# A change to a kernel

A Trainium2 kernel in raw Bass. Each change is traced through the code before it is run; then its result is given, and at the end why.

## The inputs

From the reference program:

~~~python
D_MODEL = 1024
BATCH = 1
SEQ = 256
DEPTH = 2
N_A_LAYERS = DEPTH // 2
N_B_LAYERS = DEPTH - N_A_LAYERS
EPS = 1e-6
PLE_DIM = 256
D_FF = ((8 * D_MODEL // 3 + 255) // 256) * 256
A_KEY_DIM = 128
A_HEADS = D_MODEL // A_KEY_DIM
A_VAL_DIM = D_MODEL // A_HEADS
A_WIDTH = A_HEADS * A_KEY_DIM
A_CHUNK = 64
B_HEADS = 16
B_NOPE = 128
B_ROPE = 64
B_VDIM = 128
B_Q_LORA = 512
B_KV_LORA = 256
Q_BLOCK = 128
ROPE_THETA = 10000.0
CHUNK = 64
NORM_EPS = 1e-6
SB_HEADS = 8
SB_HEAD_DIM = 64
SB_WIDTH = SB_HEADS * SB_HEAD_DIM
POOL_WINDOWS = (2, 4, 8, 16)
POOL_GROUPS = len(POOL_WINDOWS)
POOL_WIDTH = D_MODEL - SB_WIDTH
POOL_GROUP_DIM = POOL_WIDTH // POOL_GROUPS
EVEN_IN_WIDTH = 3 * SB_WIDTH + POOL_WIDTH
EVEN_MIX_WIDTH = SB_WIDTH + POOL_WIDTH
GLA_HEADS = 4
GLA_KEY_WIDTH = D_MODEL // 2
GLA_VALUE_WIDTH = D_MODEL
GLA_KEY_DIM = GLA_KEY_WIDTH // GLA_HEADS
GLA_VALUE_DIM = GLA_VALUE_WIDTH // GLA_HEADS
GLA_GATE_RANK = 16
GLA_TAU = 16.0
FFN_HIDDEN = 2816
CONV_WIDTH = 3
def setup_inputs(seed=0):
    out = dict(first_inputs(seed))
    for name, value in second_inputs(seed + 1).items():
        if name != "x":
            out[name + "_2"] = value
    return out
def setup_inputs(seed=0):
    import zlib
    import numpy as np
    out = dict(_drawn_inputs(seed))
    spreads = {}
    factors = {'a_out_gain': 3.8,
     'kv_norm_in': 8.0,
     'kv_latent_norm': 8.0,
     'b_q_norm': 8.0,
     'mix_norm_even_2': 3.008,
     'sb_q_gain_2': 8.0,
     'sb_k_gain_2': 8.0,
     'mix_norm_odd_2': 3.156,
     'gla_b_a_2': 8.0,
     'gla_o_gain_2': 6.632,
     'ffn_norm_2': 2.941,
     'ffn_conv_b_2': 5.959}
    for name, (base, spread) in spreads.items():
        noise = np.random.default_rng([zlib.crc32(name.encode()), seed]).standard_normal(out[name].shape)
        drawn = base * np.exp(spread * noise) if base else spread * noise
        out[name] = __import__('jax').numpy.asarray(drawn.astype(out[name].dtype))
    for name, factor in factors.items():
        out[name] = (out[name] * factor).astype(out[name].dtype)
    return out
~~~

## The kernel

This version passes the check below. Parts that the changes do not touch are left out, as marked.

~~~python
import numpy as np
from contextlib import ExitStack
import concourse.bass as bass
from concourse import mybir
F32 = mybir.dt.float32
F32R = mybir.dt.float32r
I32 = mybir.dt.int32
ALU = mybir.AluOpType
ACT = mybir.ActivationFunctionType
AX = mybir.AxisListType
P = 128
SEQ = 256
# ... lines 13 to 16 left out
NJ = FF // 256
# ... lines 18 to 39 left out
def segments(phases):
    segs = {}
    def add(name, n, per, T, tiles):
        segs[name] = Segment(name, n, per, T, tiles)
    def ffn(name, w_in, w_out):
        def up(j):
            return [(w_in, k, half * FF + (2 * j + n) * P) for half in range(2) for k in range(KD) for n in range(2)]
# ... lines 47 to 49 left out
        add(name + ".first", 1, *opening, lambda i: up(0))
        add(name + ".loop", NJ - 1, 3, 16, lambda i: up(i + 1) + down(i))
        add(name + ".last", 1, 1, 16, lambda i: down(NJ - 1))
    def mixer(name, n, proj, out, first, loop, last, opening=None):
        add(name + ".proj0", 1, *first, lambda i: (opening or proj)(0))
        add(name + ".proj1", 1, *first, lambda i: proj(1))
        add(name + ".loop", n - 2, *loop, lambda i: proj(i + 2) + out(i))
        add(name + ".out0", 1, *last, lambda i: out(n - 2))
        add(name + ".out1", 1, *last, lambda i: out(n - 1))
# ... lines 59 to 75 left out
    for ph in phases:
        kind, name = ph[0], ph[1]
        if kind in ("ffn", "conv"):
# ... lines 79 to 82 left out
        elif kind == "ple":
            add(name, 4, 3, 7, lambda i, w=ph[2]: [(f"ple_w_gate.{w}", k, (2 * i + n) * P) for k in range(KD) for n in range(2)]
                + [(f"ple_w_in.{w}", k, (2 * i + n) * P) for k in range(2) for n in range(2)])
        elif kind == "kv":
            add(name, 1, 3, 8, lambda i: [("kv_w_down", k, c) for k in range(KD) for c in (0, P, (256, 256))])
        elif kind == "dq":
            add(name, 1, 3, 11, lambda i: [("b_w_dq", k, n * P) for k in range(KD) for n in range(4)])
# ... lines 90 to 92 left out
        elif kind == "even":
            mixer(name, SB_PAIRS, even_proj,
                  lambda p: [("w_out_even_2", p + 4 * half, n * P) for half in range(2) for n in range(KD)],
                  (2, 16), (3, 16), (1, 16))
        elif kind == "odd":
            add(name + ".low", 1, 1, 8, lambda i: [("w_in_odd_2", k, ("pad16", 3072)) for k in range(KD)])
# ... lines 99 to 106 left out
PHASES = [
# ... lines 108 to 111 left out
    ("even", "even"), ("conv", "conv0", "ffn_w_up_2.0", "ffn_w_down_2.0"),
    ("odd", "odd"), ("conv", "conv1", "ffn_w_up_2.1", "ffn_w_down_2.1"),
]
NORM_OF = {"ffn0": ("norm_gains", 0), "hgrn": ("norm_gains", 8), "ffn1": ("norm_gains", 16), "ple0": ("norm_gains", 24),
# ... lines 116 to 118 left out
PARAMS = {}
for _name, _cols in (("norm_gains", 64), ("kv_norm_in", 8), ("kv_latent_norm", 2), ("b_q_norm", 4), ("final_norm", 8),
                     ("a_lb_logits", 16), ("a_out_gain", 1), ("mix_norm_even_2", 8), ("sb_q_gain_2", 1),
                     ("sb_k_gain_2", 1), ("pool_scale_2", 4), ("mix_norm_odd_2", 8), ("gla_b_a_2", 4),
                     ("gla_o_gain_2", 2), ("ffn_norm_2", 16), ("conv", 2 * 44 * 4)):
    PARAMS[_name] = (sum(c for _, c in PARAMS.values()), _cols)
N_PARAMS = sum(c for _, c in PARAMS.values())
CONSTS = {}
# ... lines 127 to 133 left out
def build(nc, weights, xT, pT, positions, params, pool_w, w_a2, consts, level_mask, out, phases=PHASES):
# ... lines 135 to 140 left out
    ffn_index = {ph[1]: n for n, ph in enumerate([q for q in phases if q[0] in ("ffn", "conv")])}
    ple_index = {ph[1]: n for n, ph in enumerate([q for q in phases if q[0] == "ple"])}
    conv_index = {ph[1]: n for n, ph in enumerate([q for q in phases if q[0] == "conv"])}
    acc_index = {ph[1]: n for n, ph in enumerate([q for q in phases if q[0] in ("ffn", "conv", "hgrn", "mla", "even", "odd")])}
    angles_in = phases[0][1] if phases[0][0] == "ffn" else None
    tables_from = 1 if angles_in else 0
    with ExitStack() as ctx:
        sems = {}
        def S(name):
            if name not in sems:
                sems[name] = ctx.enter_context(nc.semaphore(name))
            return sems[name]
        def sb(name, shape, dt=F32):
            return ctx.enter_context(nc.sbuf_tensor(name, shape, dt))
        def need(eng, name, value):
            if type(value) is int and value <= 0:
                return
            eng.wait_ge(S(name), value)
# ... lines 159 to 171 left out
        h_hi = sb("h_hi", [P, 2, SEQ], F32R)
        h_lo = sb("h_lo", [P, 2, SEQ], F32R)
        h_val = sb("h_val", [P, 2, SEQ])
# ... lines 175 to 177 left out
        work = sb("work", [P, 10880])
# ... lines 179 to 193 left out
        wk = ctx.enter_context(nc.psum_tensor("wk", [P, 4, 512], F32))
        def const(name, a=0, b=None):
            c0, n = CONSTS[name]
            return cst[:, c0 + a:c0 + (n if b is None else b)]
        def param(name, col=0, n=1):
            c0 = PARAMS[name][0]
            if type(col) is int:
                return par[:, c0 + col:c0 + col + n]
            return par[:, bass.ds(col + c0, n)]
# ... lines 203 to 212 left out
        def round_unit(act, seg, i, k):
            slot, turn = stream_at(seg, i, k)
            act.wait_ge(S(f"raw_landed{slot}"), turn * 16 + 16)
            need(act, "unit_used", seg.unit(i, k) - SLOTS + 1)
            nc.scalar.activation(w_hi[slot][:, 0:seg.T * P], raw[slot][:, 0:seg.T * P], ACT.Copy).then_inc(S("hi_ready"), 1)
# ... lines 218 to 256 left out
        def out_tiles(n_k):
            return [channel_tile(acc[:, n // 2, n % 2 * SEQ:n % 2 * SEQ + SEQ], h_hi[:, k, :], h_lo[:, k, :])
# ... lines 259 to 264 left out
        def pe_clear_acc(pe, name):
            pe.wait_ge(S("zero_ready"), 1)
            need(pe, "acc_read", 4 * acc_index[name])
            for b in range(4):
                nc.tensor.matmul(acc[:, b, :], zero[:, 0:P], zero[:, :], start=True, stop=False, skip_group_check=True)
        def dve_add_acc(v, name, factor, last_seg):
            def update(b):
# ... lines 272 to 275 left out
                ins = nc.vector.scalar_tensor_tensor(x[:, 2 * b:2 * b + 2, :], acc[:, b, :].rearrange("p (n t) -> p n t", n=2),
                                                     factor, x[:, 2 * b:2 * b + 2, :], ALU.mult, ALU.add)
                ins.then_inc(S("acc_read"), 1)
            return update
        def x_after(eng, n, pairs):
# ... lines 281 to 285 left out
            else:
                need(eng, "acc_read", 4 * acc_index[writers[-1][1]] + pairs)
        def x_ready(eng, name, pairs):
            x_after(eng, [ph[1] for ph in phases].index(name), pairs)
        def act_norm(act, name):
            nn = norm_index[name]
            gain, col = NORM_OF[name]
# ... lines 293 to 296 left out
            for k in range(KD):
                x_ready(act, name, k // 2 + 1)
                act_free_xhi(act, name)
                scale = both_gains[:, k:k + 1] if behind_final(name) else param(gain, col + k)
                nc.scalar.activation(x_hi[:, k, :], x[:, k, :], ACT.Copy, scale=scale).then_inc(S("xg_hi"), 1)
# ... lines 302 to 309 left out
            outputs = before[0] in ("ffn", "conv", "hgrn", "mla", "even", "odd")
            own = [s for s in segs.values() if s.name.split(".")[0] == before[1]]
            soon = phases[at][0] not in ("ffn", "conv")
# ... lines 313 to 324 left out
        fin_squares = work[:, 0:KD * SEQ].rearrange("p (k t) -> p k t", k=KD)
        fin_sum, fin_ln, fin_ln_2, fin_r1, fin_r1_sq, fin_ms, fin_r2 = (work[:, 8704 + ROWS * n:8704 + ROWS * n + ROWS] for n in range(7))
# ... lines 327 to 348 left out
        def dve_final(v):
            for k in range(KD):
                nc.vector.scalar_tensor_tensor(x[:, k, :], x[:, k, :], param("final_norm", k), fin_r1[:, 0:SEQ],
                                               ALU.mult, ALU.mult).then_inc(S("x_normed"), 1)
            v.wait_ge(S("x_normed"), KD)
        def act_free_xhi(act, name):
            u = x_free[name]
            need(act, "unit_used", u)
        def act_squares(act, name):
# ... lines 358 to 360 left out
            elif behind_final(name):
                need(act, "sumsq", nn - 1)
                for k in range(KD):
                    last = nc.scalar.activation(tmp[:, k, :], x[:, k, :], ACT.Square, scale=param("final_norm", k))
                last.then_inc(S("squares"), 1)
            else:
                need(act, "sumsq", nn)
# ... lines 368 to 383 left out
        def dve_norm(v, name, update=None):
            nn = norm_index[name]
            gain, col = NORM_OF[name]
# ... lines 387 to 389 left out
            for k in range(KD):
# ... lines 391 to 395 left out
                v.wait_ge(S("xg_hi"), xg_base[name] + k + 1)
                scale = both_gains[:, k:k + 1] if behind_final(name) else param(gain, col + k)
                nc.vector.scalar_tensor_tensor(x_lo[:, k, :], x[:, k, :], scale, x_hi[:, k, :].bitcast(F32),
                                               ALU.mult, ALU.subtract).then_inc(S("xg_lo"), 1)
            if behind_final(name):
                dve_sumsq(v, "final")
            dve_sumsq(v, name)
        def dve_sumsq(v, name):
            nn = norm_index[name]
            v.wait_ge(S("squares"), nn + 1)
            if name == "final":
                squares = fin_squares
            else:
                squares = tmp[:, :, :]
                need(v, "mean", nn - 1 if behind_final(name) else nn)
            nc.vector.tensor_reduce(norm_sum(name)[0], squares.rearrange("p k t -> p t k"), AX.X, ALU.add).then_inc(S("sumsq"), 1)
        def pe_mean(pe, name):
            if behind_final(name):
                pe_mean(pe, "final")
            nn = norm_index[name]
            total, bank = norm_sum(name)
            if nn == 0:
                pe.wait_ge(S("consts_landed"), 16)
            pe.wait_ge(S("sumsq"), nn + 1)
            nc.tensor.matmul(wk[:, bank, 0:SEQ], const("mean1024"), total, start=True, stop=True, skip_group_check=True)
            for b in range(TB):
                last = nc.tensor.matmul(wk[:, bank, SEQ + 2 * b:SEQ + 2 * b + 2], total[:, b * P:b * P + P], const("mean1024", 0, 2),
                                        start=False, stop=True, skip_group_check=True)
            last.then_inc(S("mean"), 1)
        def x_lo_ready(pe, name, k):
            pe.wait_ge(S("xg_lo"), xg_base[name] + k + 1)
        xg_base, x_free, n = {}, {}, 0
        proj_end = 0
        for ph in phases:
            name = ph[1]
            if name in norm_index:
                xg_base[name] = n
                x_free[name] = proj_end
                if ph[0] != "final":
                    n += KD
            if ph[0] != "final":
                own = [s for s in segs.values() if s.name.split(".")[0] == name]
                if ph[0] != "mla":
                    behind = {"ffn": 1, "conv": 1, "hgrn": 2, "even": 2, "odd": 2}.get(ph[0], 0)
                    proj_end = own[-1].base + own[-1].n * own[-1].per if not behind else own[-behind].base
        def ffn_segs(name):
            return segs[name + ".first"], segs[name + ".loop"], segs[name + ".last"]
        def pe_ffn(pe, name):
            first, loop, last = ffn_segs(name)
            n0 = ffn_index[name] * NJ
            def up(seg, i, j, opening=False):
                for half in range(2):
                    need(pe, "up_read", 2 * (n0 + j) - 1 + half)
                    hs = []
                    for k in range(KD):
                        for n in range(2):
                            hs.append(channel_tile(wk[:, half, n * SEQ:n * SEQ + SEQ], x_hi[:, k, :], x_lo[:, k, :],
                                                   start=(k == 0 and n == 0)))
                    if opening and half == 0:
                        for k in range(KD):
                            x_lo_ready(pe, name, k)
                            use_tiles(pe, seg, i, 2 * k, hs[2 * k:2 * k + 2])
                    elif opening:
                        use_tiles(pe, seg, i, 16, hs[:8])
                        pe_mean(pe, name)
                        use_tiles(pe, seg, i, 24, hs[8:])
                    else:
                        use_tiles(pe, seg, i, 16 * half, hs)
            up(first, 0, 0, opening=True)
            pe_clear_acc(pe, name)
            with pe.Fori(0, NJ - 1) as j:
                up(loop, j, j + 1)
                pe.wait_ge(S("h_lo_ready"), 2 * j + (2 * n0 + 1))
                use_tiles(pe, loop, j, 32, out_tiles(2)[:KD], "half_out_used", 39)
                pe.wait_ge(S("h_lo_ready"), 2 * j + (2 * n0 + 2))
                use_tiles(pe, loop, j, 40, out_tiles(2)[KD:])
            pe.wait_ge(S("h_lo_ready"), 2 * (n0 + NJ) - 1)
            use_tiles(pe, last, 0, 0, out_tiles(2)[:KD])
            pe.wait_ge(S("h_lo_ready"), 2 * (n0 + NJ))
            last_outputs(pe, last, 2)
# ... lines 476 to 482 stand in the diff
            c0 = conv_index[name] * NJ if conv else 0
            def group(j):
                if conv:
# ... lines 486 to 513 stand in the diff
            act_rstd(act, name)
            for k in range(first.per // 2, first.per):
                round_next(act, first, 0, k)
            group(0)
            hidden(0, first.base)
            if name == angles_in:
                act_angles(act)
            def body(j):
                round_next(act, loop, j, 0)
                round_next(act, loop, j, 1)
                group(j + 1)
                hidden(j + 1, loop.unit(j, 3), j + (ffn_index[name] * (NJ - 1) + 1))
                round_next(act, loop, j, 2)
            with act.Fori(0, NJ - 2) as j:
                body(j)
            body(NJ - 2)
        def dve_ffn(v, name, conv):
            first, loop, last = ffn_segs(name)
            n0 = ffn_index[name] * NJ
            c0 = conv_index[name] * NJ if conv else 0
            bank = [wk[:, b, :].rearrange("p (n t) -> p n t", n=2) for b in range(2)]
            def group(seg, i, j):
                unit_done(v, seg, i, 15 // seg.T)
                if conv:
                    need(v, "conv_last", 4 * (c0 + j) - 2)
                    need(v, "conv_two", 4 * (c0 + j) - 2)
                else:
                    need(v, "silu", n0 + j)
                o = 2 if conv else 0
                nc.vector.tensor_tensor(ff_gate[:, :, o:o + SEQ], bank[0], over_tokens(rstd[:, :], 2), ALU.mult).then_inc(S("up_read"), 1)
                unit_done(v, seg, i, 31 // seg.T)
                if conv:
                    need(v, "conv_last", 4 * (c0 + j))
                    need(v, "conv_two", 4 * (c0 + j))
                need(v, "h_ready", n0 + j)
                nc.vector.tensor_tensor(ff_up[:, :, o:o + SEQ], bank[1], over_tokens(rstd[:, :], 2), ALU.mult).then_inc(S("up_read"), 1)
                if conv:
                    for half in range(2):
# ... lines 552 to 581 stand in the diff
                nc.vector.memset(ff_up[:, :, 0:2], 0.0).then_inc(S("conv_pad"), 1)
                v.wait_ge(S("conv_pad"), 2 * conv_index[name] + 2)
            group(first, 0, 0)
            if name == angles_in:
                dve_angles(v)
            with v.Fori(0, NJ - 1) as j:
                group(loop, j, j + 1)
            return dve_add_acc(v, name, 0.5 if not conv else 1.0, last)
        class Steps:
            def __init__(self, sem, *names):
                self.sem, self.names = sem, names
            def done(self, ins, name):
                assert name in self.names
                ins.then_inc(S(self.sem), 1)
            def after(self, eng, i, name):
                need(eng, self.sem, i * len(self.names) + (self.names.index(name) + 1))
        def scan(out_, decay, add, first=0.0):
            return nc.vector.tensor_tensor_scan(out_, decay, add, first, ALU.mult, ALU.add)
        def mul(out_, a, b):
            return nc.vector.tensor_tensor(out_, a, b, ALU.mult)
        def take(*shape_of):
            at, out_ = 0, []
            for n in shape_of:
                out_.append(work[:, at:at + n])
                at += n
            assert at <= work.shape[1], at
            return out_
        def tiles(ap, n):
            return ap.rearrange("p (n t) -> p n t", n=n)
        def mixer_segs(name):
            return [segs[f"{name}.{s}"] for s in ("proj0", "proj1", "loop", "out0", "out1")]
        def out_used(name, i):
            _, _, loop, out0, _ = mixer_segs(name)
            if type(i) is int:
                if i == 0:
                    return 0
                if i == loop.n + 1:
                    return out0.unit(0, 1)
            return loop.unit(i - 1, loop.per)
        def proj_place(name, i):
            proj0, proj1, loop, _, _ = mixer_segs(name)
            if type(i) is int and i < 2:
                return (proj0, proj1)[i], 0
            return loop, i - 2
        def opening_tiles(pe, name, seg, handlers, each):
            for k in range(KD):
                x_lo_ready(pe, name, k)
                use_tiles(pe, seg[0], seg[1], each * k, handlers[each * k:each * k + each])
        def side_by_side(*hs):
            return [h for group in zip(*hs) for h in group]
        def x_tiles(dst, start, tokens=False):
            if tokens:
                return [token_tile(dst, x_hi[:, k, :], x_lo[:, k, :], start and k == 0) for k in range(KD)]
            return [channel_tile(dst, x_hi[:, k, :], x_lo[:, k, :], start and k == 0) for k in range(KD)]
        hg_f, hg_r, hg_q, hg_k, hg_lf, hg_b, hg_ex, hg_qt, hg_kt, hg_st, hg_v, hg_g, hg_sg, hg_sq, hg_ln, hg_rms, hg_n = take(
            256, 512, 256, 256, 256, 256, 2048, 2048, 2048, 384, 256, 256, 256, 256, 256, 256, 256)
        hg_diff = tmp[:, :, :].rearrange("p k t -> p (k t)")
        HG_ROUNDS = ((LEVELS, 0, 1, 2), (3, 4, 5, 6))
        HG_P_SCORES = Steps("hgrn_scores", "round_a", "across", "round_b")
        HG_P_O = Steps("hgrn_o", "o")
        HG_P_MEAN = Steps("hgrn_o_mean", "mean")
        HG_A_GATES = Steps("hgrn_sigmoids", "f", "minus_f", "log_f", "decays")
        HG_A_OUT_GATE = Steps("hgrn_gate_sigmoid", "sigmoid")
        HG_A_SQUARE = Steps("hgrn_square", "square")
        HG_A_OUT = Steps("hgrn_act_out", "ln", "rms", "hi")
        HG_V_PREP = Steps("hgrn_prepared", "f", "q", "k", "b", "diff", "scaled")
        HG_V_VALUES = Steps("hgrn_values", "v", "gate")
        HG_V_GATHER = Steps("hgrn_gathered", "a0", "a1", "a2", "a3", "across", "b0", "b1", "b2", "b3")
        HG_V_OUT = Steps("hgrn_out", "normed", "y", "lo")
        HG_V_0 = Steps("hgrn_setup", "max", "m0", "m1", "sum", "recip", "lb", "one_minus", "zeroed")
        HG_A_0 = Steps("hgrn_act_setup", "e0", "e1")
        lb, one_lb = small[:, 0:8], small[:, 8:16]
        def halves(ap, m):
            view = ap.rearrange("p (n h m) -> p n h m", h=2, m=m)
            return view[:, :, 0, :], view[:, :, 1, :]
        def pe_hgrn(pe):
            proj0, _, loop, out0, out1 = mixer_segs("hgrn")
            kt, qt = tiles(hg_kt, 8), tiles(hg_qt, 8)
            def round_(i, rnd):
                for slot, level in enumerate(HG_ROUNDS[rnd]):
# ... lines 662 to 728 left out
        def act_hgrn(act):
# ... lines 730 to 753 left out
            def hi(i):
                HG_V_OUT.after(act, i, "y")
                need(act, "unit_used", out_used("hgrn", i))
                HG_A_OUT.done(nc.scalar.activation(h_hi[:, 0, :], h_val[:, 0, :], ACT.Copy), "hi")
# ... lines 758 to 798 left out
        def dve_hgrn(v):
# ... lines 800 to 811 left out
            def prepare(i):
# ... lines 813 to 818 left out
                for level in range(LEVELS):
# ... lines 820 to 823 left out
                    nc.vector.tensor_tensor(diff_q[:, c].rearrange("p (n m) -> p n m", m=m), upper, last, ALU.subtract)
                    nc.vector.tensor_tensor(diff_k[:, c].rearrange("p (n m) -> p n m", m=m), last, lower, ALU.subtract)
                nc.vector.tensor_copy(diff_q[:, 896:1024], hg_b[:, P:SEQ])
                HG_V_PREP.done(nc.vector.tensor_tensor(diff_k[:, 896:1024], hg_b[:, P - 1:P].to_broadcast([P, P]), hg_b[:, 0:P],
                                                       ALU.subtract), "diff")
# ... lines 829 to 859 left out
            def y(i):
                HG_V_OUT.after(v, i, "normed")
                HG_A_OUT_GATE.after(v, i, "sigmoid")
                HG_V_OUT.done(nc.vector.scalar_tensor_tensor(h_val[:, 0, :], hg_n, param("a_out_gain"), hg_sg, ALU.mult, ALU.mult), "y")
            def lo(i):
                HG_A_OUT.after(v, i, "hi")
                HG_V_OUT.done(nc.vector.tensor_tensor(h_lo[:, 0, :], h_val[:, 0, :], h_hi[:, 0, :].bitcast(F32), ALU.subtract), "lo")
# ... lines 867 to 889 left out
            HG_V_0.done(nc.vector.tensor_tensor(small[:, 48:56], small[:, 16:24], small[:, 24:32], ALU.add), "sum")
# ... lines 891 to 895 left out
            HG_V_0.done(nc.vector.tensor_scalar(one_lb, lb, -1.0, 1.0, ALU.mult, ALU.add), "one_minus")
# ... lines 897 to 916 left out
        def dve_hgrn_bounds(v):
            l0, l1 = param("a_lb_logits", 0, 8), param("a_lb_logits", 8, 8)
# ... lines 919 to 921 left out
            HG_V_0.done(nc.vector.tensor_tensor(small[:, 32:40], l0, top, ALU.subtract), "m0")
            HG_V_0.done(nc.vector.tensor_tensor(small[:, 40:48], l1, top, ALU.subtract), "m1")
# ... lines 924 to 926 left out
        def pe_ple(pe, name):
            seg, p0 = segs[name], ple_index[name]
            for i in range(4):
# ... lines 930 to 937 left out
                for k in range(2):
                    for n in range(2):
                        hs.append(channel_tile(wk[:, in_bank, n * SEQ:n * SEQ + SEQ], h_hi[:, k, :], h_lo[:, k, :], k == 0 and n == 0))
# ... lines 941 to 949 left out
        def act_ple(act, name):
# ... lines 951 to 953 left out
            nc.scalar.activation(h_hi[:, :, :], p_in[:, p0, :, :], ACT.Copy).then_inc(S("ple_p_hi"), 1)
# ... lines 955 to 965 left out
        def dve_ple(v, name):
            seg, p0 = segs[name], ple_index[name]
            v.wait_ge(S("ple_p_hi"), p0 + 1)
            nc.vector.tensor_tensor(h_lo[:, :, :], p_in[:, p0, :, :], h_hi[:, :, :].bitcast(F32), ALU.subtract).then_inc(S("ple_p_lo"), 1)
            v.wait_ge(S("rstd_ready"), 2 * norm_index[name] + 2)
            for i in range(4):
# ... lines 972 to 978 left out
                PL_V.done(nc.vector.tensor_tensor(x[:, 2 * i:2 * i + 2, :], x[:, 2 * i:2 * i + 2, :], tiles(pl_mix, 2), ALU.add), "added")
# ... lines 980 to 1005 left out
        def act_latent(act, name):
# ... lines 1007 to 1019 left out
            for half in range(2):
                LA_V.after(act, li, f"normed{half}")
                k0, k1 = half * nk // 2, (half + 1) * nk // 2
                LA_A.done(nc.scalar.activation(hi[:, k0:k1, :], tiles(la_n[:, k0 * SEQ:k1 * SEQ], nk // 2), ACT.Copy), f"hi{half}")
        def dve_latent(v, name):
# ... lines 1025 to 1029 left out
            if name == "kv":
# ... lines 1031 to 1037 left out
                nc.vector.tensor_tensor(k_rope[:, :], kr_a, kr_b, ALU.add).then_inc(S("kr_turned"), 1)
# ... lines 1039 to 1041 left out
            for half in range(2):
                for k in range(half * nk // 2, (half + 1) * nk // 2):
                    last = nc.vector.scalar_tensor_tensor(la_n[:, k * SEQ:k * SEQ + SEQ], lat[:, k, :], param(gain, k), la_rms, ALU.mult, ALU.mult)
                LA_V.done(last, f"normed{half}")
            for half in range(2):
                LA_A.after(v, li, f"hi{half}")
                k0, k1 = half * nk // 2, (half + 1) * nk // 2
                LA_V.done(nc.vector.tensor_tensor(lo[:, k0:k1, :], tiles(la_n[:, k0 * SEQ:k1 * SEQ], nk // 2),
                                                  hi[:, k0:k1, :].bitcast(F32), ALU.subtract), f"lo{half}")
        def dve_angles(v):
# ... lines 1052 to 1061 left out
            for which, dst in ((0.0, sin), (0.25, cos)):
                link(nc.vector.tensor_scalar(turns, ang, 1.0 / TWO_PI, which, ALU.mult, ALU.add))
                link(nc.vector.tensor_scalar(turns, turns, ROUND, None, ALU.add))
                link(nc.vector.tensor_scalar(whole, turns, ROUND, None, ALU.subtract))
                link(nc.vector.scalar_tensor_tensor(red, whole, -TWO_PI_1, ang, ALU.mult, ALU.add))
                link(nc.vector.scalar_tensor_tensor(red, whole, -TWO_PI_2, red, ALU.mult, ALU.add))
                link(nc.vector.scalar_tensor_tensor(red, whole, -TWO_PI_3, red, ALU.mult, ALU.add))
                link(nc.vector.tensor_scalar(red, red, which * TWO_PI, PI_MAX, ALU.add, ALU.min))
# ... lines 1070 to 1173 left out
        def act_mla(act):
# ... lines 1175 to 1184 left out
            def hi(i):
                ML_V_OUT.after(act, i, "o")
                need(act, "unit_used", out_used("mla", i))
                ML_A_OUT.done(nc.scalar.activation(h_hi[:, :, :], h_val[:, :, :], ACT.Copy), "hi")
# ... lines 1189 to 1205 left out
        def dve_mla(v):
# ... lines 1207 to 1219 left out
            def rotate(i):
# ... lines 1221 to 1225 left out
                ML_V_ROT.done(nc.vector.tensor_tensor(ml_qr, ml_qa, ml_qb, ALU.add), "qr")
            def scores(i):
# ... lines 1228 to 1230 left out
                ML_V_SOFT.done(nc.vector.tensor_tensor(sc, wk[:, 2:4, 0:384], mask, ALU.add), "masked")
# ... lines 1232 to 1245 left out
            def out(i):
                ML_P_O.after(v, i, "o")
                ML_V_OUT.done(nc.vector.tensor_copy(h_val[:, :, :], tiles(wk[:, 0, :], 2)), "o")
            def lo(i):
                ML_V_OUT.after(v, i, "o")
                ML_A_OUT.after(v, i, "hi")
                ML_V_OUT.done(nc.vector.tensor_tensor(h_lo[:, :, :], h_val[:, :, :], h_hi[:, :, :].bitcast(F32), ALU.subtract), "lo")
# ... lines 1253 to 1374 left out
        def act_even(act):
# ... lines 1376 to 1398 left out
            def hi(i):
                EV_V_OUT.after(act, i, "pool")
                need(act, "unit_used", out_used("even", i))
                EV_A_OUT.done(nc.scalar.activation(h_hi[:, :, :], h_val[:, :, :], ACT.Copy), "hi")
# ... lines 1403 to 1423 left out
        def dve_even(v):
            dve_rstd(v, "even")
            nc.vector.tensor_scalar(sb_gain, param("sb_q_gain_2"), 0.125, None, ALU.mult).then_inc(S("even_gain"), 1)
# ... lines 1427 to 1430 left out
            def normed(i):
# ... lines 1432 to 1434 left out
                EV_V_NORMED.done(nc.vector.scalar_tensor_tensor(ev_k, ev_qk[:, SEQ:512], param("sb_k_gain_2"), ev_rms[:, SEQ:512],
# ... lines 1436 to 1444 left out
            def stick(i):
                EV_A_SOFTPLUS.after(v, i, "ln")
                for h in range(2):
                    last = nc.vector.scalar_tensor_tensor(ev_sp[:, h * 384:h * 384 + 384], wk[:, 2 + h, 0:384], 0.0,
                                                          ev_a[:, h * 384:h * 384 + 384], ALU.max, ALU.add)
                EV_V_STICK.done(last, "sp")
                EV_V_STICK.after(v, i, "sp")
                EV_V_STICK.done(nc.vector.tensor_tensor(per_head(ev_arg), wk[:, 2:4, 0:384], per_head(ev_sp), ALU.subtract), "arg")
                EV_V_STICK.done(nc.vector.tensor_tensor(per_head(ev_m), per_head(ev_sp), ev_visible, ALU.mult), "m")
            def weights_arg(i):
                EV_P_LATER.after(v, i, "later")
                EV_V_STICK.after(v, i, "arg")
                EV_V_LATER.done(nc.vector.tensor_tensor(per_head(ev_arg), per_head(ev_arg), wk[:, 2:4, 0:384], ALU.subtract), "arg")
# ... lines 1458 to 1460 left out
            def out(i):
# ... lines 1462 to 1464 left out
                EV_V_OUT.done(nc.vector.tensor_copy(h_val[:, 0, :], wk[:, 2, 0:SEQ]), "o")
                EV_P_O.after(v, i, "pooled")
                EV_V_OUT.done(nc.vector.tensor_copy(ev_pool, wk[:, 0, 0:SEQ]), "pooled")
            def pool(i):
                EV_P_O.after(v, i, "pool")
                EV_V_OUT.done(nc.vector.tensor_scalar(h_val[:, 1, :], wk[:, 0, SEQ:512], param("pool_scale_2", i), None, ALU.mult), "pool")
            def lo(i):
                EV_A_OUT.after(v, i, "hi")
                EV_V_OUT.done(nc.vector.tensor_tensor(h_lo[:, :, :], h_val[:, :, :], h_hi[:, :, :].bitcast(F32), ALU.subtract), "lo")
# ... lines 1474 to 1503 left out
        OD_A_SILU = Steps("odd_silu", "silu")
# ... lines 1505 to 1588 left out
        def act_odd(act):
# ... lines 1590 to 1605 left out
            def silu(i):
                OD_V_R.after(act, i, "r")
                OD_V_OUT.after(act, i - 1, "y")
                OD_A_SILU.done(nc.scalar.activation(od_sr, od_r, ACT.Silu), "silu")
# ... lines 1610 to 1620 left out
            def hi(i):
                OD_V_OUT.after(act, i, "y")
                need(act, "unit_used", out_used("odd", i))
                OD_A_OUT.done(nc.scalar.activation(h_hi[:, :, :], h_val[:, :, :], ACT.Copy), "hi")
# ... lines 1625 to 1631 left out
            silu(0)
            round_next(act, proj0, 0, 2)
            for i in range(GLA_HEADS):
# ... lines 1635 to 1645 left out
                if has_next:
# ... lines 1647 to 1651 left out
                    silu(i + 1)
# ... lines 1653 to 1657 left out
        def dve_odd(v):
# ... lines 1659 to 1669 left out
            def r(i):
                seg, at = proj_place("odd", i)
                unit_done(v, seg, at, 31 // seg.T)
                OD_A_SILU.after(v, i - 1, "silu")
                OD_V_R.done(nc.vector.tensor_tensor(tiles(od_r, 2), tiles(wk[:, 1, :], 2), over_tokens(rstd[:, :], 2), ALU.mult), "r")
            def z(i):
                OD_P_LOGIT.after(v, i, "logit")
                OD_A_OUT.after(v, i - 1, "ln")
                OD_V_KEYS.done(nc.vector.tensor_scalar(od_z, wk[:, 0, SEQ:512], param("gla_b_a_2", i), None, ALU.add), "z")
            def running_sum(i):
                OD_A_DECAY.after(v, i, "ln")
                OD_V_KEYS.after(v, i, "z")
                OD_V_KEYS.done(nc.vector.scalar_tensor_tensor(od_g, od_z, 0.0, od_a, ALU.min, ALU.subtract), "g")
# ... lines 1683 to 1711 left out
            def y(i):
                OD_V_OUT.after(v, i, "normed")
                OD_A_SILU.after(v, i, "silu")
                OD_A_OUT.after(v, i - 1, "hi")
                OD_V_OUT.after(v, i - 1, "lo")
                for n in range(2):
                    last = nc.vector.scalar_tensor_tensor(h_val[:, n, :], od_n[:, n * SEQ:n * SEQ + SEQ], param("gla_o_gain_2", n),
                                                          od_sr[:, n * SEQ:n * SEQ + SEQ], ALU.mult, ALU.mult)
                OD_V_OUT.done(last, "y")
            def lo(i):
                OD_A_OUT.after(v, i, "hi")
                OD_V_OUT.done(nc.vector.tensor_tensor(h_lo[:, :, :], h_val[:, :, :], h_hi[:, :, :].bitcast(F32), ALU.subtract), "lo")
# ... lines 1724 to 1750 left out
        def _(sp):
            tables_behind = segs[angles_in + ".loop"] if angles_in else next(iter(segs.values()))
            for s in segs.values():
                w = weights[s.name]
                def load(i, k, row, free_at):
                    need(sp, "lo_ready", free_at)
# ... lines 1757 to 1785 left out
        def _(g):
            nc.gpsimd.memset(zero[:, :].bitcast(F32), 0.0).then_inc(S("zero_ready"), 1)
            nc.gpsimd.memset(eps[:, :], EPS).then_inc(S("eps_ready"), 1)
            for s in segs.values():
                def rest(i, k):
                    slot = stream_at(s, i, k)[0]
                    g.wait_ge(S("hi_ready"), s.unit(i, k) + 1)
                    nc.gpsimd.tensor_tensor(w_lo[slot][:, 0:s.T * P], raw[slot][:, 0:s.T * P],
                                            w_hi[slot][:, 0:s.T * P].bitcast(F32), ALU.subtract).then_inc(S("lo_ready"), 1)
# ... lines 1795 to 1802 left out
        def _(act):
# ... lines 1804 to 1806 left out
            for ph in phases:
                kind, name = ph[0], ph[1]
                if kind in ("ffn", "conv"):
                    act_ffn(act, name, kind == "conv")
# ... lines 1811 to 1819 left out
        def _(pe):
            for n, ph in enumerate(phases):
# ... lines 1822 to 1824 left out
                if kind in ("ffn", "conv"):
# ... lines 1826 to 1835 left out
        def _(v):
# ... lines 1837 to 1839 left out
            for n, ph in enumerate(phases):
# ... lines 1841 to 1845 left out
                if n + 1 < len(phases) and phases[n + 1][0] == "final":
                    nc.vector.tensor_tensor(both_gains, param("final_norm", 0, KD), param("mix_norm_even_2", 0, KD),
# ... lines 1848 to 1854 left out
                if kind in ("ffn", "conv"):
                    update = dve_ffn(v, name, kind == "conv")
# ... lines 1857 to 1898 left out
    before = (j < s) * 1.0
# ... lines 1900 to 1916 left out
def _sources(a):
    src = {"a_w_in": a["a_w_in"][0], "a_w_out": a["a_w_out"][0], "kv_w_down": a["kv_w_down"], "kv_w_up": a["kv_w_up"],
# ... lines 1919 to 1921 left out
    for layer in range(2):
        for half in range(2):
            src[f"ffn_w_in.{2 * layer + half}"] = a["ffn_w_in"][layer, half]
            src[f"ffn_w_out.{2 * layer + half}"] = a["ffn_w_out"][layer, half]
        src[f"ple_w_gate.{layer}"], src[f"ple_w_in.{layer}"] = a["ple_w_gate"][layer], a["ple_w_in"][layer]
        src[f"ffn_w_up_2.{layer}"], src[f"ffn_w_down_2.{layer}"] = a["ffn_w_up_2"][layer], a["ffn_w_down_2"][layer]
    return src
def _inputs(a, phases=PHASES):
    src = _sources(a)
    arrays = {}
    for s in segments(phases)[0].values():
        w = np.zeros((s.n * s.per, P, s.T, P), np.float32)
        for i in range(s.n):
            for t, (name, row, cols) in enumerate(s.tiles(i)):
                w[i * s.per + t // s.T, :, t % s.T] = _tile(src[name], row, cols)
        arrays["w_" + s.name.replace(".", "_")] = w.reshape(s.n * s.per, P, s.T * P)
    conv = np.concatenate([a["ffn_conv_w_2"], a["ffn_conv_b_2"][:, None, :]], axis=1)
    conv = conv.reshape(2, 4, 44, P).transpose(3, 0, 2, 1).reshape(P, 2 * 44 * 4)
    by_name = {"a_out_gain": _columns(a["a_out_gain"]), "sb_q_gain_2": _columns(np.concatenate([a["sb_q_gain_2"].ravel()] * 2)),
               "sb_k_gain_2": _columns(np.concatenate([a["sb_k_gain_2"].ravel()] * 2)), "conv": conv}
# ... lines 1942 to 1958 left out
~~~

## The check

Each version is built for the chip and then run in the instruction-level simulator with its race detector on. The run must end, and the outputs must be finite and agree with the reference within bounds. A version can fail by a data race, a semaphore race, a deadlock, NaN or inf, wrong values, a read of memory that it has not written, or a refusal by the build. The simulator fills memory that was never written with NaN and refuses most reads of bytes that still belong to an earlier tile.

## Change 1, to the kernel above

~~~diff
--- before.py
+++ after.py
@@ -476,7 +476,7 @@
         ff_gate = work[:, 0:2 * 258].rearrange("p (n t) -> p n t", n=2)
         ff_up = work[:, 516:1032].rearrange("p (n t) -> p n t", n=2)
         ff_act = work[:, 1032:1032 + 512].rearrange("p (n t) -> p n t", n=2)
-        cv = [work[:, 1544 + 512 * q:2056 + 512 * q].rearrange("p (n t) -> p n t", n=2) for q in range(6)]
+        cv = [wk[:, 2 + half, :].rearrange("p (n t) -> p n t", n=2) for half in range(2)]
         def act_ffn(act, name, conv):
             first, loop, last = ffn_segs(name)
             n0 = ffn_index[name] * NJ
@@ -486,28 +486,28 @@
                     for half in range(2):
                         act.wait_ge(S("up_read"), 2 * (n0 + j) + 1 + half)
                         src = (ff_gate, ff_up)[half]
-                        need(act, "conv_one", 4 * (c0 + j) - 4 + 2 * half + 2)
+                        need(act, "h_lo_ready" if half == 0 else "h_ready", (2 if half == 0 else 1) * (n0 + j))
                         for n in range(2):
                             tile = j * 2 + (22 * half + n)
                             col = (tile + 44 * conv_index[name]) * 4
                             nc.scalar.activation(cv[half][:, n, :], src[:, n, 2:258], ACT.Identity, scale=param("conv", col + 2),
                                                  bias=param("conv", col + 3)).then_inc(S("conv_last"), 1)
                     act.wait_ge(S("conv_two"), 4 * (c0 + j) + 2)
-                    need(act, "h_ready", n0 + j)
-                    nc.scalar.activation(ff_act, cv[4], ACT.Silu).then_inc(S("silu"), 1)
+                    nc.scalar.activation(ff_act, cv[0], ACT.Silu).then_inc(S("silu"), 1)
                 else:
                     act.wait_ge(S("up_read"), 2 * (n0 + j) + 1)
                     need(act, "h_ready", n0 + j)
                     nc.scalar.activation(ff_act, ff_gate[:, :, 0:SEQ], ACT.Silu).then_inc(S("silu"), 1)
+            h_src = cv[0] if conv else h_val
             def hidden(j, used, half_used=0):
                 act.wait_ge(S("h_ready"), n0 + j + 1)
                 if type(j) is int and j == 0:
                     need(act, "unit_used", used)
                 else:
                     act.wait_ge(S("half_out_used"), half_used)
-                nc.scalar.activation(h_hi[:, 0, :], h_val[:, 0, :], ACT.Copy).then_inc(S("h_hi_ready"), 1)
+                nc.scalar.activation(h_hi[:, 0, :], h_src[:, 0, :], ACT.Copy).then_inc(S("h_hi_ready"), 1)
                 need(act, "unit_used", used)
-                nc.scalar.activation(h_hi[:, 1, :], h_val[:, 1, :], ACT.Copy).then_inc(S("h_hi_ready"), 1)
+                nc.scalar.activation(h_hi[:, 1, :], h_src[:, 1, :], ACT.Copy).then_inc(S("h_hi_ready"), 1)
             act_norm(act, name)
             for k in range(first.per // 2):
                 round_next(act, first, 0, k)
@@ -552,30 +552,26 @@
                         src = (ff_gate, ff_up)[half]
                         for n in range(2):
                             col = (j * 2 + (22 * half + n) + 44 * conv_index[name]) * 4
-                            v.wait_ge(S("conv_last"), 4 * (c0 + j) + 2 * half + n + 1)
+                            v.wait_ge(S("conv_last"), 4 * (c0 + j) + 2 * half + 2)
                             v.wait_ge(S("up_read"), 2 * (n0 + j) + 1 + half)
-                            need(v, "conv_two", 4 * (c0 + j) - 4 + 2 * half + n + 1)
-                            nc.vector.scalar_tensor_tensor(cv[2 + half][:, n, :], src[:, n, 1:257], param("conv", col + 1),
+                            nc.vector.scalar_tensor_tensor(cv[half][:, n, :], src[:, n, 1:257], param("conv", col + 1),
                                                            cv[half][:, n, :], ALU.mult, ALU.add).then_inc(S("conv_one"), 1)
-                        if half == 0:
-                            need(v, "silu", n0 + j)
-                        else:
-                            need(v, "h_ready", n0 + j)
                         for n in range(2):
                             col = (j * 2 + (22 * half + n) + 44 * conv_index[name]) * 4
                             v.wait_ge(S("conv_one"), 4 * (c0 + j) + 2 * half + n + 1)
-                            nc.vector.scalar_tensor_tensor(cv[4 + half][:, n, :], src[:, n, 0:256], param("conv", col),
-                                                           cv[2 + half][:, n, :], ALU.mult, ALU.add).then_inc(S("conv_two"), 1)
+                            nc.vector.scalar_tensor_tensor(cv[half][:, n, :], src[:, n, 0:256], param("conv", col),
+                                                           cv[half][:, n, :], ALU.mult, ALU.add).then_inc(S("conv_two"), 1)
                     v.wait_ge(S("conv_two"), 4 * (c0 + j) + 4)
                 else:
                     v.wait_ge(S("up_read"), 2 * (n0 + j) + 2)
                 v.wait_ge(S("silu"), n0 + j + 1)
                 need(v, "h_hi_ready", 2 * (n0 + j))
                 need(v, "h_lo_ready", 2 * (n0 + j))
-                nc.vector.tensor_tensor(h_val[:, :, :], ff_act, cv[5] if conv else ff_up[:, :, 0:SEQ], ALU.mult).then_inc(S("h_ready"), 1)
+                h_dst = cv[0] if conv else h_val
+                nc.vector.tensor_tensor(h_dst[:, :, :], ff_act, cv[1] if conv else ff_up[:, :, 0:SEQ], ALU.mult).then_inc(S("h_ready"), 1)
                 for k in range(2):
-                    v.wait_ge(S("h_hi_ready"), 2 * (n0 + j) + (k + 1))
-                    nc.vector.tensor_tensor(h_lo[:, k, :], h_val[:, k, :], h_hi[:, k, :].bitcast(F32), ALU.subtract).then_inc(S("h_lo_ready"), 1)
+                    v.wait_ge(S("h_hi_ready"), 2 * (n0 + j) + (2 if conv else k + 1))
+                    nc.vector.tensor_tensor(h_lo[:, k, :], h_dst[:, k, :], h_hi[:, k, :].bitcast(F32), ALU.subtract).then_inc(S("h_lo_ready"), 1)
             v.wait_ge(S("rstd_ready"), 2 * norm_index[name] + 2)
             if conv:
                 nc.vector.memset(ff_gate[:, :, 0:2], 0.0).then_inc(S("conv_pad"), 1)
~~~

### Trace

1. The diff, in order.
 - `cv` shrinks from six SBUF views in `work` to two PSUM views: `cv[0]` is `wk` bank 2 and `cv[1]` is bank 3, each [128, 2, 256] fp32.
 - ACT `group`: the `conv_one` wait becomes `h_lo_ready` (half 0) or `h_ready` (half 1). Silu reads `cv[0]`, and its own `h_ready` wait goes.
 - ACT `hidden`: the source becomes `cv[0]` when conv.
 - DVE first tap: waits for both `conv_last` counts of the half, works in place, and loses the `conv_two` wait.
 - DVE: the `silu`/`h_ready` waits between taps go. The second tap is in place.
 - DVE product: writes `cv[0]` from `ff_act` and `cv[1]`. The `h_lo` subtraction reads `cv[0]` after two `h_hi_ready` counts.

2. Shape and space. `wk` is `[P, 4, 512]` F32, so one index of the middle dim is 512 × 4 = 2048 bytes, exactly one bank. `rearrange("p (n t) -> p n t", n=2)` gives [128, 2, 256], the size of the old views. No allocation grows. `cv[2]` to `cv[5]` have no remaining use in the hunks; every one there is renumbered.

3. Operand legality. The Trainium skill's PSUM page lets ScalarE and VectorE write 4-byte dtypes to PSUM and lets a VectorE instruction take at most one tensor from it.
 - Taps: `src` is SBUF, `cv[half]` is PSUM, and the pointer scalar `param(...)` is SBUF: one PSUM tensor.
 - Product: `ff_act` is SBUF, `cv[1]` is PSUM, and the output `cv[0]` is fp32 PSUM: one PSUM input.
 - Subtraction: `cv[0]` is PSUM and `h_hi` is SBUF. Its output `h_lo` is SBUF.
 - ACT writes `cv[half]` as fp32, and GpSimd touches none of it. All are legal.

4. First trip of conv0, with n0 = N, c0 = 0, j = 0. ACT waits `up_read` 2N+1, then `h_lo_ready` 2N, which earlier ffn phases have supplied at two per group. It writes bank 2 twice (`conv_last` 1, 2). It then waits `up_read` 2N+2 and `h_ready` N, and writes bank 3 (`conv_last` 3, 4). DVE half 0 waits `conv_last` 2, so ACT has finished with bank 2 before DVE enters. ACT may then be in bank 3 while DVE is in bank 2: different banks. DVE half 1 waits `conv_last` 4, after which ACT has left bank 3. With the old n+1 count, DVE would have met ACT in one bank; the new count closes that.

5. Is an in-place tap ordered with its predecessor on DVE? The first taps of n = 0 and n = 1 write disjoint columns. The second tap waits `conv_one` 4(c0+j)+2·half+n+1, which the first tap of the same n completes. That covers read after write and write after write. The final `v.wait_ge(S("conv_two"), 4 * (c0 + j) + 4)` precedes the product, so `cv[1]` is complete when read.

6. Silu against DVE. ACT waits `conv_two` 4(c0+j)+2, so both bank 2 second taps are complete. DVE may already be in half 1, bank 3. Silu reads bank 2 and writes `ff_act` in SBUF. DVE returns to bank 2 only in the product, after `v.wait_ge(S("silu"), n0 + j + 1)`. No overlap.

7. The removed `h_ready` wait before Silu protected `ff_act` against the previous product. ACT now waits `h_ready` n0+j in half 1 of the same group, earlier in its program, so the product of j−1 has completed before Silu j. The old `silu` and `h_ready` waits on DVE protected `cv[4]` and `cv[5]` from reuse. DVE now reaches `cv[half]` only after ACT's rewrite of it through `conv_last`, and ACT's rewrite carries the replacement waits.

8. Product, `h_hi` and `h_lo`. The product writes bank 2 and raises `h_ready` to n0+j+1. ACT waits for that in `hidden`, reads bank 2 twice and raises `h_hi_ready` to 2(n0+j)+1 and +2. With the old k+1 count DVE would read bank 2 while ACT still copied the second half, a collision of two readers by the PSUM page. The new code waits for +2 at both k, so ACT has left the bank. That wait also implies the product completed, through ACT's `h_ready` wait.

9. Middle trip, ACT `body(j)`, then `group(j+1)`. Half 0 waits `h_lo_ready` 2(n0+j+1), so both subtractions of group j have left bank 2 before ACT overwrites it. Half 1 waits `h_ready` n0+j+1, so the product of group j has left bank 3. ACT's own earlier reads (Silu, two copies) are complete because the product waited on `silu` and the subtractions on `h_hi_ready`.

10. Could the longer waits close a cycle? The subtraction of group j+1 for k = 0 now also waits for ACT's second copy, which waits `unit_used` at `loop.unit(j, 3)`. Those are units of PE trip j, whose outputs need `h_lo_ready` up to 2j + (2·n0 + 2), group j only. PE first asks for group j+1's value in trip j+1. Trip j's up products need `up_read` counts of group j, already given. For group 0 both copies already used `first.base`. ACT's new wait on group j's `h_lo` depends on `hidden(j)`, which stands earlier on ACT, and on DVE subtractions with no further PE wait. No cycle appears. The body of `round_next` is left out, but its order relative to `hidden` is unchanged.

11. Reuse of `ff_gate` and `ff_up`. The DVE rewrite of `ff_gate` waits `conv_last` and `conv_two` at 4(c0+j)−2, and `ff_up` waits at 4(c0+j). ACT's reads of the source still count in `conv_last`; DVE's first tap precedes the `conv_two` it feeds. Those counts stay at four per group.

12. Other users of banks 2 and 3. PE's up products go to `wk[:, half, ...]`, banks 0 and 1. The mean goes to a bank from `norm_sum`, whose lines are left out. If it is 2 or 3, `pe_mean` runs in the opening. DVE waits `rstd_ready` 2·norm_index+2 before any `up_read`, and ACT's first bank 2 write waits `up_read` after `act_rstd`. So mean writes and reads precede it whichever bank it is.

13. Phase borders. Entering from even, PE's older writes to banks 2 and 3 precede its up products, whose consumption gives `up_read`. DVE raises that only after its own even work. MATMULs complete in program order by the tensor engine page. Leaving for odd, PE waits `h_lo_ready` 2(n0+NJ) in `pe_ffn` before its last outputs, hence before any odd matmul. That is the last access to bank 2, and bank 3's is earlier.

14. Written bits. Vector and scalar writes leave `has_written` alone by the PSUM page, and no matmul accumulates onto conv data. The printed mean opens with `start=True` and clears its bank. Printed x tiles start likewise.

15. Last trip and non-conv path. `body(NJ - 2)` runs group NJ−1 with int counts; DVE's Fori covers 1 to NJ−1. Both give four `conv_last`, `conv_one` and `conv_two` per group, two `h_lo_ready`. Without conv, `h_src` and `h_dst` are `h_val` and the wait remains k+1, as before. The arithmetic of the taps is unchanged in fp32, so values hold.

16. Weighing. The riskiest new access is bank 2, shared by ACT and DVE through taps, Silu, product and copies. It is closed by the waits `conv_last` +2, `conv_two` +2, `silu`, `h_ready` n0+j+1, `h_hi_ready` +2 and `h_lo_ready` 2(n0+j). Bank 3 is closed by `conv_last` +4 and `h_ready`. No fault stands in the printed lines; the remaining doubt lies in the unprinted helpers. The forecast is a pass.

Verdict before the run: it passes the check (chance of passing: 89 in 100).

### Result

The version passed the check. It also gave the right result on a Trainium2 chip.

## Why change 1 passed

A near version failed with a data race:

~~~text
PsumBankConflict: PSUM bank conflict (core 0): DVE READ(wk) and the earlier Activation WRITE(wk) both use PSUM bank 6, partitions 0-31, and nothing orders them: the earlier instruction is Activation instruction #685 and engine DVE is only synchronized with Activation instructions through #684.
Prior Instruction I-2327 : ACT Activation out=[dt.float32@wk_set+1280:[[2048, 128], [1, 256]]] in=[dt.float32@work_set+260:[[10880, 128], [1, 256]], dt.float32@par_set+154:[[499, 128], [1, 1]], dt.float32@par_set+153:[[499, 128], [1, 1]], 0] func=ActivationFunctionType.Identity  update:S[conv_last]++1
[cut]
~~~

From that version to this one:

~~~diff
--- before.py
+++ after.py
@@ -553,5 +553,5 @@
                         for n in range(2):
                             col = (j * 2 + (22 * half + n) + 44 * conv_index[name]) * 4
-                            v.wait_ge(S("conv_last"), 4 * (c0 + j) + 2 * half + n + 1)
+                            v.wait_ge(S("conv_last"), 4 * (c0 + j) + 2 * half + 2)
                             v.wait_ge(S("up_read"), 2 * (n0 + j) + 1 + half)
                             nc.vector.scalar_tensor_tensor(cv[half][:, n, :], src[:, n, 1:257], param("conv", col + 1),
@@ -571,5 +571,5 @@
                 nc.vector.tensor_tensor(h_dst[:, :, :], ff_act, cv[1] if conv else ff_up[:, :, 0:SEQ], ALU.mult).then_inc(S("h_ready"), 1)
                 for k in range(2):
-                    v.wait_ge(S("h_hi_ready"), 2 * (n0 + j) + (k + 1))
+                    v.wait_ge(S("h_hi_ready"), 2 * (n0 + j) + (2 if conv else k + 1))
                     nc.vector.tensor_tensor(h_lo[:, k, :], h_dst[:, k, :], h_hi[:, k, :].bitcast(F32), ALU.subtract).then_inc(S("h_lo_ready"), 1)
             v.wait_ge(S("rstd_ready"), 2 * norm_index[name] + 2)
~~~

The riskiest place is the first tap, where ACT and DVE share one PSUM bank. ACT fills `cv[half]` with two `activation` writes, one per `n`, and DVE then works on it in place.

The rule is from the Trainium skill's PSUM page and the near version's message: accesses by two engines to one bank and quadrant must be ordered, even at disjoint columns. `v.wait_ge(S("conv_last"), 4 * (c0 + j) + 2 * half + 2)` makes DVE wait for both writes.

The near version waited `+ n + 1`. Its message names an ACT write at `wk_set+1280`. That is 1024 + 256, the `n = 1` half of `cv[0]`, reported as PSUM bank 6. DVE was synchronized only through Activation #684, while the write was #685. The DVE side is given only as `READ(wk)`; it is likely the `n = 0` first tap. In the kernel before the change, `cv` lay in `work`, in SBUF, so an element-wise count sufficed.

The second differing line guards the same kind of meeting. Without it, the `k = 0` subtraction could read `cv[0]` while ACT copies `k = 1`. No run shows that collision separately: not run. Bank reuse is kept by `h_lo_ready` for `cv[0]` and `h_ready` for `cv[1]`.

The trace in hindsight. The forecast was right. Step 4 decided it: it required `conv_last` 2 for bank 2 and 4 for bank 3, and said that the `n + 1` count would let DVE meet ACT in one bank, which the near version's message bears out. Step 8 found the matching reader pair, and step 9 the reuse waits.

Recounted for group j+1, the wait `2 * (n0 + j + 1)` covers both subtractions of group j.

Steps 10, 12, 13 and 14 rest partly on left-out lines: `round_next`, `norm_sum`, `act_rstd` and the neighbouring phases' matmuls. The passing run settles those doubts for the simulator, and the separate chip result shows correct output there.

To carry over. When buffers shared by ScalarE and VectorE move from SBUF to PSUM, recheck every semaphore count that released one part of a buffer while the other engine still worked on another part: the ordering must cover the whole bank and quadrant, for reads as well as writes.
